# A change to a kernel

A Trainium2 kernel in Tile. Each change is traced through the code before it is run; then its result is given, and at the end why.

## The inputs

From the reference program:

~~~python
D_MODEL = 1024
BATCH = 1
SEQ = 256
DEPTH = 1
ATTN_HEADS = 8
HEAD_DIM = 64
ATTN_W = ATTN_HEADS * HEAD_DIM
MOBA_BLOCK = 256
MOBA_TOPK = 3
Q_CHUNK = 64
POOL_GROUPS = 4
POOL_GROUP_W = 128
POOL_W = POOL_GROUPS * POOL_GROUP_W
POOL_WINDOWS = (2, 4, 8, 16)
NUM_BUCKETS = 32
MAX_DISTANCE = 128
D_FF = 2816
CONV_W = 3
EPS = 1e-6
IN_W = 3 * ATTN_W + POOL_W + 2 * D_MODEL
DEPTH_2 = 2
N_MIXERS = 2
A_Q_HEADS = D_MODEL // HEAD_DIM
A_KV_HEADS = A_Q_HEADS // 4
A_GROUP = A_Q_HEADS // A_KV_HEADS
WINDOW = 128
B_HEADS = D_MODEL // HEAD_DIM
BLOCK = 128
REL_BUCKETS = 32
REL_MAX_DIST = 128
FORGET_BIAS_INIT = 2.0
N_A_LAYERS = (DEPTH_2 + 1) // 2
N_B_LAYERS = DEPTH_2 // 2
A_IN = (A_Q_HEADS + 2 * A_KV_HEADS) * HEAD_DIM
B_IN = 3 * B_HEADS * HEAD_DIM + B_HEADS
_drawn_inputs = setup_inputs
def setup_inputs(seed=0):
    out = dict(first_inputs(seed))
    for name, value in second_inputs(seed + 1).items():
        if name != "x":
            out[name + "_2"] = value
    return out
def setup_inputs(seed=0):
    import zlib
    import numpy as np
    out = dict(_drawn_inputs(seed))
    spreads = {}
    factors = {'ada_b': 3.575,
     'norm1_g': 8.0,
     'q_norm_g': 8.0,
     'k_norm_g': 8.0,
     'rel_bias': 8.0,
     'pool_scale': 8.0,
     'w_branch_attn': 6.409,
     'norm2_g': 8.0,
     'conv_b': 8.0,
     'norm_g_2': 7.436,
     'swa_q_g_2': 8.0,
     'swa_k_g_2': 8.0,
     'swa_sink_2': 64.0,
     'fox_b_f_2': 28.769,
     'fox_q_g_2': 8.0,
     'fox_k_g_2': 8.0}
    for name, (base, spread) in spreads.items():
        noise = np.random.default_rng([zlib.crc32(name.encode()), seed]).standard_normal(out[name].shape)
        drawn = base * np.exp(spread * noise) if base else spread * noise
        out[name] = __import__('jax').numpy.asarray(drawn.astype(out[name].dtype))
    for name, factor in factors.items():
        out[name] = (out[name] * factor).astype(out[name].dtype)
    return out
~~~

## The kernel

This version passes the check below. Parts that the changes do not touch are left out, as marked.

~~~python
from collections import deque
from contextlib import ExitStack
import numpy as np
import concourse.bass as bass
from concourse import mybir
F32 = mybir.dt.float32
F32R = mybir.dt.float32r
AF = mybir.ActivationFunctionType
ALU = mybir.AluOpType
AX = mybir.AxisListType
P = 128
S = 256
D = 1024
KT = 8
DFF = 2816
FT = 22
EPS = 1e-6
NEG = -1e30
W1 = S + 2
RING = 6
UNITS = 5
POOL_WINDOWS = (2, 4, 8, 16)
_SM = [
# ... lines 24 to 27 left out
_CS = [("ident", 128), ("flip", 128), ("tri", 256), ("mask", 256), ("inv", 64)]
_OH = 766
def _cols(spec):
    at, out = 0, {}
    for n, w in spec:
        out[n] = (at, at + w)
        at += w
    return out, at
SMC, NSM = _cols(_SM)
CSC, NCS = _cols(_CS)
class K:
    def __init__(self, ctx, tc, a, out):
        self.tc, self.nc, self.a, self.out = tc, tc.nc, a, out
        ctx.enter_context(tc.manual_schedule())
        PS = bass.MemoryType.PSUM
        ep = lambda name, bufs=1, **k: ctx.enter_context(tc.tile_pool(name=name, bufs=bufs, **k))
# ... lines 44 to 50 left out
        self.ps = ep("ps", space=PS)
# ... lines 52 to 57 left out
        self.used = 0
        self.ready = deque()
        self.side = deque()
        self.pairs = deque()
# ... lines 62 to 66 left out
        self.quiet = False
# ... lines 68 to 70 left out
    def add_w(self, src, cols, cuts):
        self.items.append(dict(kind="w", src=src, cols=cols, cuts=cuts))
    def add_ada(self, pair, k, mode):
        self.items.append(dict(kind="ada", src=self.a["ada1" if pair < 3 else "ada2"][pair if pair < 3 else pair - 3, k],
                               cols=2048, pair=pair, k=k, mode=mode))
    def pump(self):
        while self.n_dma < len(self.items) and (self.n_dma < RING or self.items[self.n_dma - RING].get("done")):
            it = self.items[self.n_dma]
            if self.n_dma in self.hooks:
                self.hooks.pop(self.n_dma)()
            t = self.wr.tile([P, 2048], F32, name=f"w{self.n_dma}", tag="w")
            self.nc.sync.dma_start(t[:, : it["cols"]], it["src"])
            it["tile"] = t
            self.n_dma += 1
    def prep_one(self, force=False):
# ... lines 86 to 104 left out
        hi = self.sp.tile([P, 1024], F32R, name=f"h{self.n_unit}", tag="uh")
        lo = self.sp.tile([P, 1024], F32R, name=f"l{self.n_unit}", tag="ul")
# ... lines 107 to 116 left out
    def low_halves(self):
        todo, self.lows = self.lows, []
        for lo, src, hi, it in todo:
            self.nc.vector.tensor_tensor(lo, src, hi.bitcast(F32), op=ALU.subtract)
            it["done"] = True
    def prep(self, n=1):
        self.low_halves()
        while n and self.prep_one():
            self.low_halves()
            n -= 1
    def unit(self):
        while not self.ready:
            assert self.prep_one(True), "the stream stands still"
        if len(self.lows) >= len(self.ready):
            self.low_halves()
        return self.ready.popleft()
    def tick(self, last=False):
        self.aux_step()
        if not (last or self.quiet):
            self.low_halves()
            self.prep_one()
        self.credit = self.credit + self.rate if self.side else 0.0
        while self.credit >= 1:
            self.credit -= 1
            self.side_step()
    def side_step(self):
        while self.side:
            try:
                next(self.side[0])
                return True
            except StopIteration:
                self.side.popleft()
        return False
    def aux_step(self):
        for g in list(self.aux):
            if next(g, self) is self:
                self.aux.remove(g)
    def flush_side(self):
        while self.aux or self.side:
            self.aux_step()
            self.side_step()
    def soon(self, g):
        if next(g, self) is not self:
            self.aux.append(g)
    def run_deferred(self, now=False):
        todo, self.deferred = self.deferred, []
        for it in todo:
            it[0] -= 1
            if it[0] < 0 or now:
                it[1]()
            else:
                self.deferred.append(it)
    def sm(self, name, j=0, w=1):
        lo = SMC[name][0] + j
        return self.smt[:, lo : lo + w]
    def cs(self, name, lo=0, hi=None):
        b, e = CSC[name]
        return self.cst[:, b + lo : e if hi is None else b + hi]
    def ptile(self, tag, bufs=1, cols=512, name=None):
        return self.ps.tile([P, cols], F32, name=name or tag, tag=tag, bufs=bufs)
    def mm(self):
        t = self.ps.tile([P, 2, 512], F32, name="mm", tag="mm", bufs=2)
        return t[:, :, :S], [t[:, 0, :S], t[:, 1, :S]]
    def mm_wide(self):
        t = self.ps.tile([P, 2, 512], F32, name="mm", tag="mm", bufs=2)
        return t, [t[:, 0, :W1], t[:, 1, :W1]]
    def wtile(self, shape, tag, bufs, dt=F32):
        return self.wk.tile(shape, dt, name=tag, tag=tag, bufs=bufs)
    def split(self, hi, lo, src):
        self.nc.scalar.copy(hi, src)
        self.soon(self.low(hi, lo, src))
    def low(self, hi, lo, src):
        yield
        self.nc.vector.tensor_tensor(lo, src, hi.bitcast(F32), op=ALU.subtract)
# ... lines 191 to 228 left out
    def ada_done(self, p):
        nc = self.nc
        st = self.pair[p]
        if st["acc"]:
# ... lines 233 to 236 left out
            if st["part"]:
                nc.vector.tensor_tensor(self.modacc, ps, self.modacc, op=ALU.add)
        else:
            ps = st["pe"]
        tr = self.wtile([P, 512], "qn", 2)
        nc.vector.transpose(tr, self.modacc if st["part"] else ps)
        mod = self.cp.tile([P, 16], F32, name=f"mod{p}", tag=f"mod{p}")
        bias = self.sm("adab", p * 16, 16) if p < 3 else self.sm("adab2", (p - 3) * 16, 16)
        nc.vector.tensor_tensor(mod, tr.rearrange("p (b j) -> p b j", j=32)[:, :, 0], bias, op=ALU.add)
        for i in range(2):
            v = 2 * p + i
            m = mod[:, 8 * i : 8 * i + 8]
            if p < 3:
                what, g = ["b", "a", "g", "b", "a", "g"][v], [0, 0, 0, 1, 1, 1][v]
                key = ("one", g)
                ng = self.sm("n1g" if g == 0 else "n2g", 0, 8)
                half = False
            else:
                v -= 6
                l, m3, j = v // 9, (v % 9) // 3, v % 3
                what, key = "bag"[j], (l, m3)
                ng = self.sm("ng2", (3 * l + m3) * 8, 8)
                half = m3 != 1
            if what == "a":
                g32 = self.cp.tile([P, 8], F32, name=f"g32{p}", tag=f"g32{p}{i}")
                nc.vector.tensor_scalar(g32, ng, 32.0, None, op0=ALU.mult)
                nc.vector.scalar_tensor_tensor(m, m, 1.0, g32, op0=ALU.add, op1=ALU.mult)
            elif what == "g" and half:
                nc.vector.tensor_scalar(m, m, 0.5, None, op0=ALU.mult)
            self.mods[key + (what,)] = m
    def square(self, n):
        nc = self.nc
        sq = self.wtile([P, S], "sq", 3)
        nc.scalar.activation(sq, self.x[n], AF.Square)
        if n == 0:
            self.nacc = self.wtile([P, S], "nacc", 1)
            self.sq0 = sq
        elif n == 1:
            nc.vector.tensor_tensor(self.nacc, self.sq0, sq, op=ALU.add)
        else:
            nc.vector.tensor_tensor(self.nacc, self.nacc, sq, op=ALU.add)
    def factor(self, n):
        nc = self.nc
        a = self.mods[self.key + ("a",)][:, n : n + 1]
        hh, hl = self.hs[n]
        nc.scalar.activation(hh[:, :S], self.x[n], AF.Identity, scale=a)
        nc.vector.scalar_tensor_tensor(hl[:, :S], self.x[n], a, hh[:, :S].bitcast(F32), op0=ALU.mult, op1=ALU.subtract)
    def fresh(self, key):
        nc = self.nc
        self.key = key
        hh = self.hp.tile([P, KT, W1], F32R, name="hh", tag="hh")
        hl = self.hp.tile([P, KT, W1], F32R, name="hl", tag="hl")
        self.hs = [(hh[:, n], hl[:, n]) for n in range(KT)]
        b = self.mods[key + ("b",)].unsqueeze(2).broadcast_to([P, KT, 2])
        nc.scalar.copy(hh[:, :, S:], b)
        nc.vector.tensor_tensor(hl[:, :, S:], b, hh[:, :, S:].bitcast(F32), op=ALU.subtract)
    def warm(self):
        self.nc.scalar.activation(self.junk, self.ones[:, :1], AF.Abs_reciprocal_sqrt)
    def rstd(self):
        nc = self.nc
        eps = 1024 * EPS
        ss = self.ptile("S", 2)[:, :S]
        nc.tensor.matmul(ss, self.ones, self.nacc, start=True, stop=True)
        y = self.wtile([P, S], "ny", 1)
        nc.scalar.activation(y, ss, AF.Abs_reciprocal_sqrt, bias=self.eps)
        t = self.wtile([P, S], "nu", 1)
        nc.vector.scalar_tensor_tensor(t, y, -0.5, y, op0=ALU.mult, op1=ALU.mult)
        nc.vector.scalar_tensor_tensor(t, ss, eps, t, op0=ALU.add, op1=ALU.mult)
        nc.vector.scalar_tensor_tensor(y, t, 1.5, y, op0=ALU.add, op1=ALU.mult)
        return y
    def norm(self, y, lo=0, hi=KT):
        nc = self.nc
        a, b = self.mods[self.key + ("a",)], self.mods[self.key + ("b",)]
        ts = {}
        for n in range(lo, hi + 1):
            if n < hi:
                ts[n] = self.wtile([P, S], "nt", 3)
                nc.vector.scalar_tensor_tensor(ts[n], self.x[n], a[:, n : n + 1], y, op0=ALU.mult, op1=ALU.mult)
                nc.scalar.activation(self.hs[n][0][:, :S], ts[n], AF.Identity, bias=b[:, n : n + 1])
            if n > lo:
                m = n - 1
                nc.vector.scalar_tensor_tensor(self.hs[m][1][:, :S], ts[m], b[:, m : m + 1], self.hs[m][0][:, :S].bitcast(F32),
                                               op0=ALU.add, op1=ALU.subtract)
        self.h = [(u[:, :S], v[:, :S]) for u, v in self.hs]
    def first(self, i):
        self.run_deferred()
        wide, outs = self.mm_wide()
        if i == 0:
            self.prep(1)
        self.ws(outs, self.hs[:4], stop=False)
        hi, lo, n = self.unit()
        self.ws(outs, self.hs[4:6], start=False, stop=False, unit=(hi[:, :512], lo[:, :512], 512), used=0)
        if i == 0:
            self.y = self.rstd()
            self.prep(1)
        self.ws(outs, self.hs[6:], start=False, unit=(hi[:, 512:], lo[:, 512:], 512))
        if i == 1:
            self.norm(self.y)
            self.quiet = False
        z = self.wtile([P, 2, S], "qn", 2)
        bw = self.wtile([P, 2], "bw", 2)
        self.nc.vector.tensor_copy(bw, wide[:, :, S])
        self.nc.vector.tensor_tensor(z, wide[:, :, :S], self.y.unsqueeze(1).broadcast_to([P, 2, S]), op=ALU.mult)
        return z, bw
    def ws(self, outs, xs, start=True, stop=True, wide=256, unit=None, base=0, used=1):
        hi, lo, n = unit or self.unit()
        rows = n // wide
        assert rows == len(xs)
        for r in range(rows):
            xh, xl = xs[r]
            for j, o in enumerate(outs):
                c = r * wide + base + j * P
                a, z = start and r == 0, stop and r == rows - 1
                self.nc.tensor.matmul(o, hi[:, c : c + P], xh, start=a, stop=False)
                self.nc.tensor.matmul(o, hi[:, c : c + P], xl, start=False, stop=False)
                self.nc.tensor.matmul(o, lo[:, c : c + P], xh, start=False, stop=z)
            if r == rows - 1:
                self.used += used
            self.tick(stop and r == rows - 1)
    def xs(self, outs, xs, start=True, stop=True):
        hi, lo, n = self.unit()
        rows = n // 256
        for r in range(rows):
            xh, xl = xs[r]
            wh, wl = hi[:, r * 256 : r * 256 + 256], lo[:, r * 256 : r * 256 + 256]
            for j, o in enumerate(outs):
# ... lines 363 to 367 left out
            if r == rows - 1:
                self.used += 1
            self.tick(stop and r == rows - 1)
    def proj(self, how):
        self.run_deferred()
        both, outs = self.mm()
        how(outs, self.h[:4], stop=False)
        how(outs, self.h[4:], start=False)
        return both
    def ffn(self, gate, after, conv=False):
        nc = self.nc
        ar = [self.ar.tile([P, 8, 2, S], F32R, name=f"g{i}", tag=f"ar{i}") for i in range(3)]
        gh = lambda i: (ar[i // 8][:, i % 8, 0, :], ar[i // 8][:, i % 8, 1, :])
        for i in range(FT):
            if i < 2:
                self.soon((self.conv_act if conv else self.act)(i, gh(i), *self.first(i)))
            else:
                self.soon((self.conv_act if conv else self.act)(i, gh(i), self.proj(self.ws)))
        for j in range(4):
            _, outs = self.mm()
            us = [4, 4, 4, 4, 3, 3]
            at = 0
            for n, u in enumerate(us):
                if n % 2 == 0:
                    self.run_deferred()
                xs = [gh(at + q) for q in range(u)]
                at += u
                if n < 5:
                    self.ws(outs, xs, start=n == 0, stop=False)
                else:
                    self.quiet = j == 3
                    self.ws(outs, xs, start=False)
                    self.resid(outs, j, gate)
                    after(j)
    def act(self, i, dst, z, bw=None):
        nc = self.nc
        s = self.wtile([P, 384], "p", 6)[:, :S]
        if bw is None:
            nc.scalar.activation(s, z[:, 0], AF.Silu)
        else:
            nc.scalar.activation(s, z[:, 0], AF.Silu, bias=bw[:, 0:1])
        yield
        if bw is None:
            nc.vector.tensor_tensor(s, s, z[:, 1], op=ALU.mult)
        else:
            nc.vector.scalar_tensor_tensor(s, z[:, 1], bw[:, 1:2], s, op0=ALU.add, op1=ALU.mult)
        yield
        nc.scalar.copy(dst[0], s)
        yield
        nc.vector.tensor_tensor(dst[1], s, dst[0].bitcast(F32), op=ALU.subtract)
    def conv_act(self, i, dst, z, bw=None):
        nc = self.nc
        if bw is not None:
            for j in range(2):
                nc.scalar.activation(z[:, j], z[:, j], AF.Identity, bias=bw[:, j : j + 1])
        ys = []
        for j in range(2):
            u = j * FT + i
            y = self.wtile([P, 384], "p", 6)[:, :S]
            nc.scalar.activation(y, z[:, j], AF.Identity, bias=self.sm("cb", u), scale=self.sm("cw", 3 * u + 2))
            ys.append(y)
        yield
        for j in range(2):
            w = self.sm("cw", 3 * (j * FT + i), 3)
            for d in (1, 2):
                nc.vector.scalar_tensor_tensor(ys[j][:, d:], z[:, j, : S - d], w[:, 2 - d : 3 - d], ys[j][:, d:],
                                               op0=ALU.mult, op1=ALU.add)
        yield
        yield
# ... lines 437 to 439 left out
        yield
        nc.vector.tensor_tensor(s, s, v, op=ALU.mult)
        yield
        nc.scalar.copy(dst[0], s)
        yield
        nc.vector.tensor_tensor(dst[1], s, dst[0].bitcast(F32), op=ALU.subtract)
    def resid(self, outs, j, gate):
        g = self.mods[gate]
        for i in range(2):
            n = 2 * j + i
            self.nc.vector.scalar_tensor_tensor(self.x[n], outs[i], g[:, n : n + 1], self.x[n], op0=ALU.mult, op1=ALU.add)
    def to_norm(self, key):
        def f(j):
            if j == 0:
                self.fresh(key)
            if j == 1:
                self.warm()
            for n in (2 * j, 2 * j + 1):
                self.square(n)
            for n in (2 * j, 2 * j + 1):
                self.factor(n)
        return f
    def to_out(self, j):
        for n in (2 * j, 2 * j + 1):
            self.nc.sync.dma_start(self.out[n * P : n * P + P, :], self.x[n])
    def qk(self, both, dst, gains, then=None, by="ident"):
        nc = self.nc
        sq = self.wtile([P, 2, 256], "qn", 2)
        nc.scalar.activation(sq, both, AF.Square)
        yield
        r = self.wtile([P, 8], "r8", 2)
        nc.vector.tensor_reduce(r, sq.rearrange("p t (h d) -> p (t h) d", d=64), axis=AX.X, op=ALU.add)
        nc.vector.tensor_scalar(r, r, 64 * EPS, None, op0=ALU.add)
        nc.gpsimd.tensor_tensor(r, r, self.mhalf, op=ALU.pow)
        yield
        yield
        yield
        qn = self.wtile([P, 2, 256], "qn", 2)
        for t in range(2):
            nc.vector.tensor_tensor(qn[:, t].rearrange("p (h d) -> p h d", d=64), both[:, t].rearrange("p (h d) -> p h d", d=64),
                                    r[:, 4 * t : 4 * t + 4].unsqueeze(2).broadcast_to([P, 4, 64]), op=ALU.mult)
        yield
        yield
        yield
        yield
        ps = self.ptile("T")
        for j in range(2):
            for t in range(2):
                nc.tensor.transpose(ps[:, j * 256 + t * P : j * 256 + t * P + P], qn[:, t, j * P : j * P + P], self.cs(by))
        for d, g in zip(dst, gains):
            nc.scalar.activation(d, ps.rearrange("p (j s) -> p j s", j=2), AF.Identity, scale=g)
        if then is not None:
            then()
    def attend(self, pairs):
        self.pairs.extend(pairs)
        if not self.side:
            self.side.append(self.heads())
    def heads(self):
        one = two = None
        while self.pairs or one or two:
            pr = self.pairs.popleft() if self.pairs else None
            if pr is not None:
                self.scores(pr)
            if one is not None:
                self.scale(one)
            if pr is not None or one is not None:
                yield
            if pr is not None:
                self.soften(pr)
            if two is not None:
                self.turn(two, 0)
            if pr is not None or two is not None:
                yield
            if two is not None:
                self.turn(two, 1)
                yield
                self.values(two)
                self.n_done += 1
                yield
            one, two = pr, one
    def need(self, n):
        while self.n_done < n:
            self.aux_step()
            self.side_step()
        while self.aux:
            self.aux_step()
    def scores(self, pr):
        nc = self.nc
        pr["s"] = []
        for i in range(2):
            ps = self.ptile("S", 2)
            nc.tensor.matmul(ps[:, 0:128], pr["qT"][:, 0:128], pr["kz"][i][:, 0:128], start=True, stop=True, skip_group_check=True)
            nc.tensor.matmul(ps[:, 128:384], pr["qT"][:, 128:256], pr["kz"][i], start=True, stop=True, skip_group_check=True)
            pr["s"].append(ps)
    def soften(self, pr):
        nc = self.nc
        st = self.wtile([P, 3, 2, 2], "st", 4)
        pr["st"], pr["p"] = st, []
        sink = pr.get("sink")
        for i in range(2):
            ps = pr["s"][i]
            p = self.wtile([P, 384], "p", 6)
            b0, b1 = pr["bias"][i](p)
            init = 3e38 if sink is None else self.nsink[:, sink[i] : sink[i] + 1]
            nc.vector.tensor_tensor_reduce(p[:, 0:128], ps[:, 0:128], b0, -1.0, init, ALU.add, ALU.min, st[:, 0, i, 0:1])
            nc.vector.tensor_tensor_reduce(p[:, 128:384], ps[:, 128:384], b1, -1.0, init, ALU.add, ALU.min, st[:, 0, i, 1:2])
            pr["p"].append(p)
            if sink is not None:
                nc.vector.tensor_scalar(st[:, 2, i], st[:, 0, i], self.sm("sink", sink[i]), None, op0=ALU.add)
        for i, p in enumerate(pr["p"]):
            for j, c in enumerate((slice(0, 128), slice(128, 384))):
                nc.scalar.activation(p[:, c], p[:, c], AF.Exp, bias=st[:, 0, i, j : j + 1], scale=-1.0, accum_out=st[:, 1, i, j : j + 1])
        if sink is not None:
            nc.scalar.activation(st[:, 2], st[:, 2], AF.Exp)
    def scale(self, pr):
        nc = self.nc
        st = pr["st"]
        if pr.get("sink") is not None:
            nc.vector.tensor_tensor(st[:, 1], st[:, 1], st[:, 2], op=ALU.add)
        nc.vector.reciprocal(st[:, 1], st[:, 1])
        for i, p in enumerate(pr["p"]):
            nc.vector.tensor_scalar(p[:, 0:128], p[:, 0:128], st[:, 1, i, 0:1], None, op0=ALU.mult)
            nc.vector.tensor_scalar(p[:, 128:384], p[:, 128:384], st[:, 1, i, 1:2], None, op0=ALU.mult)
    def turn(self, pr, i):
        nc = self.nc
        p = pr["p"][i]
        ps = self.ptile("T")
        for j in range(3):
            nc.tensor.transpose(ps[:, j * P : j * P + P], p[:, j * P : j * P + P], self.cs(pr["by"]))
        pt = self.wtile([P, 384], "pt", 2)
        nc.scalar.copy(pt, ps[:, :384])
        pr.setdefault("pt", []).append(pt)
    def values(self, pr):
        nc = self.nc
        o = self.ptile("O")
        for i in range(2):
            nc.tensor.matmul(o[64 * i : 64 * i + 64, 0:256], pr["v"][i][:, 0], pr["pt"][i][:, 0:256],
                             start=True, stop=False, skip_group_check=True)
        for i in range(2):
            nc.tensor.matmul(o[64 * i : 64 * i + 64, 128:256], pr["v"][i][:, 1], pr["pt"][i][:, 256:384],
                             start=False, stop=True, skip_group_check=True)
        self.split(*pr["dst"], o[:, :S])
    def toeplitz(self, rel, rows, oh, name):
        nc = self.nc
        h = rel.shape[-1]
        ps = self.ptile("T")
        nc.tensor.matmul(ps[:h, :383], rel[:33], oh[:33], start=True, stop=True)
        t = self.wtile([P, 384], "pt", 2)
        nc.vector.tensor_copy(t[:h, :383], ps[:h, :383])
        scr = self.dr.tile([h, 383], F32, name=name)
        nc.gpsimd.dma_start(scr, t[:h, :383])
        return scr
    def load_bias(self, dst, scr, h):
        s = scr[:]
        self.nc.gpsimd.dma_start(dst, bass.AP(tensor=s.tensor, offset=s.offset, ap=[[1, P], [383, h], [1, S]]))
    def setup(self):
        nc, a = self.nc, self.a
        cp = self.cp
        self.smt = cp.tile([P, NSM], F32, name="smt")
        nc.sync.dma_start(self.smt, a["small"])
        self.x = []
        xt = self.xp.tile([P, KT, S], F32, name="xt")
        nc.sync.dma_start(xt, a["x"])
        self.x = [xt[:, n, :] for n in range(KT)]
        self.cst = cp.tile([P, NCS], F32, name="cst")
        self.ones = cp.tile([P, P], F32, name="ones")
        nc.vector.memset(self.ones, 1.0)
        self.mhalf = cp.tile([P, 8], F32, name="mhalf")
        nc.vector.memset(self.mhalf, -0.5)
        self.eps = cp.tile([P, 1], F32, name="eps")
        nc.vector.memset(self.eps, 1024 * EPS)
        self.junk = cp.tile([P, 1], F32, name="junk")
        self.acc = cp.tile([P, 2048], F32, name="acc")
        self.modacc = cp.tile([P, 512], F32, name="modacc")
        self.cact = cp.tile([P, 16], F32, name="cact")
        nc.scalar.activation(self.cact, self.sm("c", 0, 16), AF.Silu)
        self.crep = []
        for i in range(2):
            t = cp.tile([P, 8, 32], F32, name=f"crep{i}")
            nc.vector.tensor_copy(t, self.cact[:, 8 * i : 8 * i + 8].unsqueeze(2).broadcast_to([P, 8, 32]))
            self.crep.append(t)
        self.nsink = cp.tile([P, 16], F32, name="nsink")
        nc.vector.tensor_scalar(self.nsink, self.sm("sink", 0, 16), -1.0, None, op0=ALU.mult)
        self.kg = {}
        for n in ("kg", "skg", "fkg"):
            t = cp.tile([P, 2], F32, name=f"{n}2")
# ... lines 626 to 630 left out
    def load_consts(self):
        nc = self.nc
        nc.sync.dma_start(self.cst, self.a["consts"])
        self.oh = self.ar.tile([P, _OH], F32, name="oh", tag="ar0")
        nc.sync.dma_start(self.oh[:33], self.a["onehot"])
    def biases(self):
        self.scr1 = self.toeplitz(self.sm("rb", 0, 8), 33, self.oh[:, 0:383], "scr1")
        self.scr2 = self.toeplitz(self.sm("rb2", 0, 16), 33, self.oh[:, 383:766], "scr2")
    def block1_mixer(self, key, gate, after):
        nc = self.nc
        ar1 = self.ar.tile([P, 16, S], F32R, name="b1b", tag="ar1")
        at = [(ar1[:, 2 * i], ar1[:, 2 * i + 1]) for i in range(4)]
        pl = [(ar1[:, 8 + 2 * i], ar1[:, 9 + 2 * i]) for i in range(4)]
        ar2 = self.ar.tile([P, 16, S], F32, name="b1c", tag="ar2")
        for g in range(2):
# ... lines 646 to 648 left out
            self.soon(self.qk(self.proj(self.xs), [qT], [self.sm("qg")], by="flip"))
            self.soon(self.qk(self.proj(self.xs), kz, [self.kg["kg"][:, s : s + 1] for s in range(2)]))
            if g == 0:
                self.biases()
                ar0 = self.ar.tile([P, 16, S], F32, name="b1a", tag="ar0")
                sga, sgp, bt = ar0[:, 0:8], ar0[:, 8:16], ar0[:, 8:16]
                self.load_bias(bt, self.scr1, 8)
            self.tokens(v)
            pairs = []
            for j in range(2):
                hs = [4 * g + 2 * j + s for s in range(2)]
                pairs.append(dict(
                    qT=qT[:, j], kz=[kz[s][:, j] for s in range(2)],
                    v=[v[:, :, (2 * j + s) * 64 : (2 * j + s) * 64 + 64] for s in range(2)],
                    bias=[lambda p, h=h: (bt[:, h, 128:256], bt[:, h, 0:256]) for h in hs],
                    dst=at[2 * g + j], by="flip"))
            self.attend(pairs)
        ext = [self.wtile([P, 16 + S], "sq", 3) for i in range(2)]
        for e in ext:
            nc.vector.memset(e[:, :16], 0.0)
        for i in range(2):
            outs = self.proj(self.ws)
            self.soon(self.pool(outs, i, ext, pl))
        self.rate = 1.0
        for i in range(4):
            outs = self.proj(self.ws)
            if i == 0:
                self.flush_side()
            nc.scalar.activation(sga[:, 2 * i : 2 * i + 2], outs, AF.Sigmoid)
        for i in range(4):
            outs = self.proj(self.ws)
            nc.scalar.activation(sgp[:, 2 * i : 2 * i + 2], outs, AF.Sigmoid)
        self.flush_side()
        mt = self.ar.tile([P, 2, 8, S], F32R, name="b1m", tag="ar2")
        m = [(mt[:, 0, i], mt[:, 1, i]) for i in range(8)]
        for ch in range(2):
            for src, gt in ((at, sga), (pl, sgp)):
                for np_ in range(2):
                    self.run_deferred()
                    both, outs = self.mm()
                    self.ws(outs, src)
                    n = slice(ch * 4 + np_ * 2, ch * 4 + np_ * 2 + 2)
                    nc.vector.tensor_tensor(gt[:, n], both, gt[:, n], op=ALU.mult)
                    if gt is sgp:
                        nc.vector.tensor_tensor(sga[:, n], sga[:, n], sgp[:, n], op=ALU.add)
                        self.split(mt[:, 0, n], mt[:, 1, n], sga[:, n])
        self.mix_out(m, gate, after, 0)
    def pool(self, outs, i, ext, pl):
        nc = self.nc
        for j in range(2):
            g = 2 * i + j
            w = POOL_WINDOWS[g]
            pt = self.wtile([P, S], "nt", 3)
            nc.scalar.copy(pt, outs[:, j])
            nc.scalar.copy(ext[0][:, 16:], outs[:, j])
            cur, d = 0, 1
            while d < w:
                nc.vector.tensor_tensor(ext[1 - cur][:, 16:], ext[cur][:, 16:], ext[cur][:, 16 - d : 16 - d + S], op=ALU.add)
                cur, d = 1 - cur, 2 * d
            e = ext[cur]
            z = self.wtile([P, S], "ny", 1)
            nc.vector.scalar_tensor_tensor(z, e[:, 16:], 1.0 / w, pt, op0=ALU.mult, op1=ALU.subtract)
            f = self.wtile([P, 16], "f16", 2)
            nc.vector.tensor_tensor(f, e[:, 16:32], self.cs("inv", 16 * g, 16 * g + 16), op=ALU.mult)
            nc.vector.tensor_tensor(z[:, :16], f, pt[:, :16], op=ALU.subtract)
            yield
            yield
            yield
            ps = self.ptile("T")
            nc.tensor.matmul(ps[:, :S], self.sm("poolw", 128 * g, 128), z, start=True, stop=True)
            t = self.wtile([P, S], "nu", 1)
            nc.scalar.activation(t, ps[:, :S], AF.Identity, scale=self.sm("psc", g))
            self.split(*pl[g], t)
            yield
    def tokens(self, v):
        self.nc.scalar.copy(v, self.proj(self.xs))
    def turned(self, i, then):
        nc = self.nc
        z, bw = self.first(i)
        def rest():
            for j in range(2):
                nc.scalar.activation(z[:, j], z[:, j], AF.Identity, bias=bw[:, j : j + 1])
            yield
            yield
            ps = self.ptile("T").rearrange("p (t c) -> p t c", t=2)
            for j in range(2):
                for t in range(2):
                    nc.tensor.transpose(ps[:, t, j * P : j * P + P], z[:, j, t * P : t * P + P], self.cs("ident"))
            yield from then(ps)
        self.soon(rest())
    def keep(self, v):
        def f(ps):
            self.nc.scalar.copy(v, ps)
            yield
        return f
    def mix_out(self, at, gate, after, late=8):
        self.rate = 1.0
        outs = {}
        for j in (2, 3, 0, 1):
            self.run_deferred()
            outs[j] = self.mm()[1]
            self.need(min(late, 3))
            self.ws(outs[j], at[0:3], stop=False)
            self.need(min(late, 6))
            self.ws(outs[j], at[3:6], start=False, stop=j > 1)
            if j > 1:
                self.resid(outs[j], j, gate)
        self.flush_side()
        for j in range(4):
            if j % 2 == 0:
                hi, lo, n = self.unit()
            if j > 1:
                outs[j] = self.mm()[1]
            c = slice(512 * (j % 2), 512 * (j % 2) + 512)
            self.quiet = j == 3
            self.ws(outs[j], at[6:], start=j > 1, unit=(hi[:, c], lo[:, c], 512), used=j % 2)
            self.resid(outs[j], j, gate)
            after(j)
    def swa_mixer(self, gate, after):
        bt = self.ar.tile([P, 16, S], F32, name="swab", tag="ar0")
        self.load_bias(bt, self.scr2, 16)
        ar1 = self.ar.tile([P, 16, S], F32R, name="swaa", tag="ar1")
        at = [(ar1[:, 2 * i], ar1[:, 2 * i + 1]) for i in range(8)]
        ar2 = self.ar.tile([P, 16, S], F32, name="swac", tag="ar2")
        kz = [ar2[:, 2 * s : 2 * s + 2] for s in range(2)]
        v = ar2[:, 4:6]
        self.rate, self.n_done = 1.15, 0
        self.turned(0, lambda ps: self.qk(ps, kz, [self.kg["skg"][:, s : s + 1] for s in range(2)]))
        for i in range(4):
            qT = ar2[:, 6 + 2 * (i % 3) : 8 + 2 * (i % 3)]
            pairs = []
            for j in range(2):
                hs = [8 * (i // 2) + 4 * s + 2 * (i % 2) + j for s in range(2)]
                kv = [2 * (i // 2) + s for s in range(2)]
                pairs.append(dict(
                    qT=qT[:, j], kz=[kz[s][:, i // 2] for s in range(2)],
                    v=[v[:, :, u * 64 : u * 64 + 64] for u in kv],
                    bias=[lambda p, h=h: (bt[:, h, 128:256], bt[:, h, 0:256]) for h in hs],
                    sink=hs, dst=at[2 * i + j], by="flip"))
            norm = lambda ps, qT=qT, pairs=pairs: self.qk(ps, [qT], [self.sm("sqg")], by="flip", then=lambda: self.attend(pairs))
            if i == 0:
                self.turned(1, norm)
                self.tokens(v)
            else:
                self.soon(norm(self.proj(self.xs)))
        self.mix_out(at, gate, after)
    def fox_gates(self, o, fb, fq):
        nc = self.nc
        x = self.wtile([P, S], "ny", 1)[:16]
        nc.scalar.activation(x, o[:16], AF.Identity, bias=self.sm("fb")[:16])
        e = self.wtile([P, S], "nu", 1)[:16]
        nc.vector.scalar_tensor_tensor(e, x, -1.0, x, op0=ALU.mult, op1=ALU.max)
        nc.scalar.activation(e, e, AF.Exp, scale=-1.0)
        nc.scalar.activation(e, e, AF.Ln, bias=self.ones[:16, :1])
        yield
        nc.vector.scalar_tensor_tensor(x, x, 0.0, e, op0=ALU.min, op1=ALU.subtract)
        yield
        ps = self.ptile("T")
        for t in range(2):
            nc.tensor.transpose(ps[:, 16 * t : 16 * t + 16], x[:, t * P : t * P + P], self.cs("ident", 0, 16)[:16])
        lf = self.wtile([P, 2, 16], "lf", 1)
        nc.vector.tensor_copy(lf, ps[:, :32].rearrange("p (t h) -> p t h", t=2))
        yield
        tri = self.cs("tri")
        ps = self.ptile("T")
        nc.tensor.matmul(ps[:16, :S], lf[:, 0], tri, start=True, stop=False, skip_group_check=True)
        nc.tensor.matmul(ps[:16, P:S], lf[:, 1], tri[:, :P], start=False, stop=True, skip_group_check=True)
        nf = self.wtile([P, S], "nt", 3)[:16]
        nc.vector.tensor_scalar(nf, ps[:16, :S], -1.0, None, op0=ALU.mult)
        scr = self.dr.tile([16, S], F32, name="scrf")
        nc.gpsimd.dma_start(scr, nf)
        s = scr[:]
        nc.gpsimd.dma_start(fb, bass.AP(tensor=s.tensor, offset=s.offset, ap=[[0, P], [S, 16], [1, S]]))
        yield
        ps = self.ptile("T")
        nc.tensor.matmul(ps[:, 0:16], tri[:, :P], lf[:, 0], start=True, stop=True, skip_group_check=True)
        nc.tensor.matmul(ps[:, 16:32], self.ones, lf[:, 0], start=True, stop=False, skip_group_check=True)
        nc.tensor.matmul(ps[:, 16:32], tri[:, :P], lf[:, 1], start=False, stop=True, skip_group_check=True)
        nc.vector.tensor_copy(fq, ps[:, :32].rearrange("p (t h) -> p t h", t=2))
    def fox_bias(self, d, h, fb, fq):
        nc = self.nc
        mask = self.cs("mask")
        nc.vector.scalar_tensor_tensor(d[:, 0:128], fb[:, h, 0:128], fq[:, 0, h : h + 1], mask[:, 128:256], op0=ALU.add, op1=ALU.add)
        nc.vector.scalar_tensor_tensor(d[:, 128:384], fb[:, h], fq[:, 1, h : h + 1], mask, op0=ALU.add, op1=ALU.add)
        return d[:, 0:128], d[:, 128:384]
    def fox_mixer(self, gate, after):
        fb = self.ar.tile([P, 16, S], F32, name="foxb", tag="ar0")
        ar1 = self.ar.tile([P, 16, S], F32R, name="foxa", tag="ar1")
        at = [(ar1[:, 2 * i], ar1[:, 2 * i + 1]) for i in range(8)]
        ar2 = self.ar.tile([P, 16, S], F32, name="foxc", tag="ar2")
        fq = self.wtile([P, 2, 16], "fq", 1)
        self.rate, self.n_done = 0.5, 0
        for g in range(4):
            b = 8 * (g % 2)
            qT, v = ar2[:, b : b + 2], ar2[:, b + 6 : b + 8]
            kz = [ar2[:, b + 2 + 2 * s : b + 4 + 2 * s] for s in range(2)]
            pairs = []
            for j in range(2):
                hs = [4 * g + 2 * j + s for s in range(2)]
                pairs.append(dict(
                    qT=qT[:, j], kz=[kz[s][:, j] for s in range(2)],
                    v=[v[:, :, (2 * j + s) * 64 : (2 * j + s) * 64 + 64] for s in range(2)],
                    bias=[lambda p, h=h: self.fox_bias(p, h, fb, fq) for h in hs],
                    dst=at[2 * g + j], by="ident"))
            norms = [lambda ps, qT=qT: self.qk(ps, [qT], [self.sm("fqg")]),
                     lambda ps, kz=kz, pairs=pairs: self.qk(ps, kz, [self.kg["fkg"][:, s : s + 1] for s in range(2)],
                                                            then=lambda: self.attend(pairs))]
            if g == 0:
                for i in range(2):
                    self.turned(i, norms[i])
                self.run_deferred()
                o = self.mm()[1][0]
                self.ws([o], self.h, wide=P)
                self.soon(self.fox_gates(o, fb, fq))
            else:
                for f in norms:
                    self.soon(f(self.proj(self.xs)))
            self.tokens(v)
        self.mix_out(at, gate, after)
FULL = [0, 1024, 2048]
def stream(k, a):
    def up(t):
        return [(t[i], 2048, FULL) for i in range(FT)]
    def down(t):
        return [(t[j, :, lo * 256 : hi * 256], (hi - lo) * 256, [0, (hi - lo) * 128, (hi - lo) * 256])
                for j in range(4) for lo, hi in ((0, 8), (8, 16), (16, 22))]
    def whole(t, n):
        return [(t[i], 2048, FULL) for i in range(n)]
    def out(t):
        return [(t[:, c : c + 1536], 1536, [0, 768, 1536]) for c in range(0, 6144, 1536)] + [(t[:, 6144:], 2048, FULL)]
    br = [(a[n][c], 2048, FULL) for c in range(2) for n in ("wba", "wbp")]
    fox = whole(a["fox_in"], 12)
    phases = [
        (whole(a["w_in"], 16) + br + out(a["w_out"]), [(16, 6, 22, "ve")]),
        (up(a["w_up"]) + down(a["w_down"]), [(8, 3, 19, "pe"), (9, 24, 33, "ve")]),
        (up(a["w13"][0]) + down(a["w2"][0]), [(8, 4, 20, "ve"), (9, 22, 32, "ve")]),
        (whole(a["swa_in"], 6) + out(a["swa_out"]), [(6, 3, 9, "pe")]),
        (up(a["w13"][1]) + down(a["w2"][1]), [(8, 4, 20, "ve"), (9, 22, 32, "ve")]),
        (up(a["w13"][2]) + down(a["w2"][2]), [(6, 4, 20, "ve"), (9, 22, 32, "ve")]),
        (fox[:2] + [(a["fox_f"], 1024, [0, 1024])] + fox[2:] + out(a["fox_out"]), []),
        (up(a["w13"][3]) + down(a["w2"][3]), []),
    ]
    todo = deque((p, q) for p in range(1, 12) for q in range(8))
    for q in range(8):
        k.add_ada(0, q, "pe")
    for ws, parts in phases:
        at = {}
        for n, lo, hi, mode in parts:
            for r in range(n):
                at.setdefault(lo + int(r * (hi - lo) / n), []).append(mode)
        for c, w in enumerate(ws):
            for mode in at.get(c, []):
                k.add_ada(*todo.popleft(), mode)
            k.add_w(*w)
    assert not todo
    its = k.items
    for i, it in enumerate(its):
        if it["kind"] == "ada":
            nx = its[i + 1] if i + 1 < len(its) else {}
            it["last"] = not (nx.get("kind") == "ada" and nx["mode"] == it["mode"] and nx["pair"] == it["pair"])
def body(tc, a, out, stop=99):
    with ExitStack() as ctx:
# ... lines 911 to 921 left out
        for _ in range(7):
# ... lines 923 to 925 left out
        k.norm(y)
        nxt = lambda i, key: k.to_out if stop == i else k.to_norm(key)
        k.block1_mixer(N1, N1 + ("g",), nxt(0, N2))
        if stop == 0:
            return
        k.ffn(N2 + ("g",), nxt(1, (0, 0)), conv=True)
        if stop == 1:
            return
# ... lines 934 to 949 left out
def _bucket(dist):
    n = np.maximum(dist, 0)
    nf = np.maximum(n, 1).astype(np.float32)
    large = 16 + (np.log(nf / np.float32(16)) / np.float32(np.log(8.0)) * np.float32(16)).astype(np.int32)
    return np.where(n < 16, n, np.minimum(large, 31))
def _lay(i):
    f = lambda n: np.asarray(i[n])
    vec = lambda v: v.reshape(-1, P).T
    rep = lambda v: np.tile(v.reshape(-1), 2).reshape(P, 1)
    def cols(w):
        r, n = w.shape
        return np.ascontiguousarray(w.reshape(r // P, P, n // 256, 256).transpose(2, 1, 0, 3)).reshape(n // 256, P, r * 2)
    def out(w):
        a = w.reshape(8, P, 4, 256)
        c = lambda j, lo, hi: a[lo:hi, :, j].transpose(1, 0, 2).reshape(P, -1)
        return np.concatenate([c(j, 0, 6) for j in (2, 3, 0, 1)] + [c(j, 6, 8) for j in range(4)], axis=1)
    def up(w):
        return np.ascontiguousarray(w.reshape(8, P, 2, FT, P).transpose(3, 1, 0, 2, 4)).reshape(FT, P, 2048)
    def branch(w):
        return np.ascontiguousarray(w.reshape(4, P, 2, 2, 256).transpose(2, 1, 3, 0, 4)).reshape(2, P, 2048)
    def ada(w):
        v = w.shape[1] // D
        return w.reshape(8, P, v // 2, 2, 8, 4, 32).transpose(2, 0, 1, 5, 3, 4, 6)
# ... lines 973 to 998 left out
    sm = np.zeros((P, NSM), np.float32)
    def put(n, v):
        lo, hi = SMC[n]
        sm[: v.shape[0], lo:hi] = v
# ... lines 1003 to 1026 left out
        lo, hi = CSC[n]
# ... lines 1028 to 1036 left out
def kernel(**inputs):
    import concourse.bacc as _bacc
    import concourse.tile as _tile
    from concourse.bass_utils import run_bass_kernel_spmd as _run
    nc = _bacc.Bacc("TRN2", target_bir_lowering=False, num_devices=1)
    lay = _lay(inputs)
    a = {n: nc.dram_tensor(f"in_{n}", v.shape, F32, kind="ExternalInput").ap() for n, v in lay.items()}
    out = nc.dram_tensor("out_0_dram", (D, S), F32, kind="ExternalOutput").ap()
    with _tile.TileContext(nc) as tc:
        body(tc, a, out)
    r = _run(nc, [{f"in_{n}": v for n, v in lay.items()}], core_ids=[0])
    return np.ascontiguousarray(r.results[0]["out_0_dram"].T).reshape(1, S, D)
~~~

## The check

Each version is built for the chip and then run in the instruction-level simulator with its race detector on. The run must end, and the outputs must be finite and agree with the reference within bounds. A version can fail by a data race, a semaphore race, a deadlock, NaN or inf, wrong values, a read of memory that it has not written, or a refusal by the build. The simulator fills memory that was never written with NaN and refuses most reads of bytes that still belong to an earlier tile. Tile gives a tile its slot at its first write; tiles of one tag take their slots in the order in which the code first writes them, while other ready work may be reordered; a deadlock over slots is found when the kernel is built.

## Change 1, to the kernel above

~~~diff
--- before.py
+++ after.py
@@ -318,25 +318,33 @@
                 nc.vector.scalar_tensor_tensor(self.hs[m][1][:, :S], ts[m], b[:, m : m + 1], self.hs[m][0][:, :S].bitcast(F32),
                                                op0=ALU.add, op1=ALU.subtract)
         self.h = [(u[:, :S], v[:, :S]) for u, v in self.hs]
-    def first(self, i):
+    def first(self, i, flags=False):
         self.run_deferred()
         wide, outs = self.mm_wide()
         if i == 0:
             self.prep(1)
-        self.ws(outs, self.hs[:4], stop=False)
-        hi, lo, n = self.unit()
-        self.ws(outs, self.hs[4:6], start=False, stop=False, unit=(hi[:, :512], lo[:, :512], 512), used=0)
+        if flags:
+            hi, lo, n = self.unit()
+            w, outs, m = P, outs[:1], 1
+            a, b = (hi[:, :768], lo[:, :768], 768), (hi[:, 768:], lo[:, 768:], 256)
+            self.ws(outs, self.hs[:6], stop=False, unit=a, used=0, wide=P)
+        else:
+            self.ws(outs, self.hs[:4], stop=False)
+            hi, lo, n = self.unit()
+            w, m = 2 * P, 2
+            a, b = (hi[:, :512], lo[:, :512], 512), (hi[:, 512:], lo[:, 512:], 512)
+            self.ws(outs, self.hs[4:6], start=False, stop=False, unit=a, used=0)
         if i == 0:
             self.y = self.rstd()
             self.prep(1)
-        self.ws(outs, self.hs[6:], start=False, unit=(hi[:, 512:], lo[:, 512:], 512))
+        self.ws(outs, self.hs[6:], start=False, unit=b, wide=w)
         if i == 1:
             self.norm(self.y)
             self.quiet = False
         z = self.wtile([P, 2, S], "qn", 2)
         bw = self.wtile([P, 2], "bw", 2)
-        self.nc.vector.tensor_copy(bw, wide[:, :, S])
-        self.nc.vector.tensor_tensor(z, wide[:, :, :S], self.y.unsqueeze(1).broadcast_to([P, 2, S]), op=ALU.mult)
+        self.nc.vector.tensor_copy(bw[:, :m], wide[:, :m, S])
+        self.nc.vector.tensor_tensor(z[:, :m], wide[:, :m, :S], self.y.unsqueeze(1).broadcast_to([P, m, S]), op=ALU.mult)
         return z, bw
     def ws(self, outs, xs, start=True, stop=True, wide=256, unit=None, base=0, used=1):
         hi, lo, n = unit or self.unit()
@@ -464,11 +472,13 @@
             self.nc.sync.dma_start(self.out[n * P : n * P + P, :], self.x[n])
     def qk(self, both, dst, gains, then=None, by="ident"):
         nc = self.nc
-        sq = self.wtile([P, 2, 256], "qn", 2)
-        nc.scalar.activation(sq, both, AF.Square)
+        sq = [self.wtile([P, S], "sq", 3) for t in range(2)]
+        for t in range(2):
+            nc.scalar.activation(sq[t], both[:, t], AF.Square)
         yield
         r = self.wtile([P, 8], "r8", 2)
-        nc.vector.tensor_reduce(r, sq.rearrange("p t (h d) -> p (t h) d", d=64), axis=AX.X, op=ALU.add)
+        for t in range(2):
+            nc.vector.tensor_reduce(r[:, 4 * t : 4 * t + 4], sq[t].rearrange("p (h d) -> p h d", d=64), axis=AX.X, op=ALU.add)
         nc.vector.tensor_scalar(r, r, 64 * EPS, None, op0=ALU.add)
         nc.gpsimd.tensor_tensor(r, r, self.mhalf, op=ALU.pow)
         yield
@@ -729,7 +739,10 @@
             for j in range(2):
                 nc.scalar.activation(z[:, j], z[:, j], AF.Identity, bias=bw[:, j : j + 1])
             yield
-            yield
+            while self.quiet:
+                yield
+            for _ in range(12 * i):
+                yield
             ps = self.ptile("T").rearrange("p (t c) -> p t c", t=2)
             for j in range(2):
                 for t in range(2):
@@ -792,10 +805,13 @@
             else:
                 self.soon(norm(self.proj(self.xs)))
         self.mix_out(at, gate, after)
-    def fox_gates(self, o, fb, fq):
-        nc = self.nc
-        x = self.wtile([P, S], "ny", 1)[:16]
-        nc.scalar.activation(x, o[:16], AF.Identity, bias=self.sm("fb")[:16])
+    def fox_gates(self, z, bw, fb, fq):
+        nc = self.nc
+        x = z[:16, 0]
+        nc.vector.tensor_tensor(bw[:16, :1], bw[:16, :1], self.sm("fb")[:16], op=ALU.add)
+        nc.scalar.activation(x, x, AF.Identity, bias=bw[:16, :1])
+        while self.quiet:
+            yield
         e = self.wtile([P, S], "nu", 1)[:16]
         nc.vector.scalar_tensor_tensor(e, x, -1.0, x, op0=ALU.mult, op1=ALU.max)
         nc.scalar.activation(e, e, AF.Exp, scale=-1.0)
@@ -854,12 +870,9 @@
                      lambda ps, kz=kz, pairs=pairs: self.qk(ps, kz, [self.kg["fkg"][:, s : s + 1] for s in range(2)],
                                                             then=lambda: self.attend(pairs))]
             if g == 0:
-                for i in range(2):
-                    self.turned(i, norms[i])
-                self.run_deferred()
-                o = self.mm()[1][0]
-                self.ws([o], self.h, wide=P)
-                self.soon(self.fox_gates(o, fb, fq))
+                self.soon(self.fox_gates(*self.first(0, True), fb, fq))
+                self.turned(1, norms[0])
+                self.soon(norms[1](self.proj(self.xs)))
             else:
                 for f in norms:
                     self.soon(f(self.proj(self.xs)))
@@ -885,7 +898,7 @@
         (whole(a["swa_in"], 6) + out(a["swa_out"]), [(6, 3, 9, "pe")]),
         (up(a["w13"][1]) + down(a["w2"][1]), [(8, 4, 20, "ve"), (9, 22, 32, "ve")]),
         (up(a["w13"][2]) + down(a["w2"][2]), [(6, 4, 20, "ve"), (9, 22, 32, "ve")]),
-        (fox[:2] + [(a["fox_f"], 1024, [0, 1024])] + fox[2:] + out(a["fox_out"]), []),
+        ([(a["fox_f"], 1024, [0, 1024])] + fox + out(a["fox_out"]), []),
         (up(a["w13"][3]) + down(a["w2"][3]), []),
     ]
     todo = deque((p, q) for p in range(1, 12) for q in range(8))
~~~

### Trace

Step 1. Hunks in order.
- `first(i, flags=False)`: the flags branch uses one 1024-column unit as 768 + 256, `wide=P`, one bank of the "mm" pair, and writes `z[:, :1]` and `bw[:, :1]`.
- `qk`: the squares move from one "qn" tile (2 slots) to two "sq" tiles (3 slots), and the reduction splits in two.
- `turned.rest`: holds while `self.quiet`, then yields `12 * i` times before taking "T".
- `fox_gates`: takes z and bw from `first`, puts x in `z[:16, 0]`, adds fb into bw, and holds while quiet.
- `fox_mixer` g == 0: gates first, then `turned(1, norms[0])` (queries), then `norms[1]` (keys, with `attend`) on a plain `proj`.
- `stream`: `fox_f` moves to the head of the fox phase.

Step 2. Do the new `first` shapes agree? `hi[:, :768]` with n=768, wide=128 gives rows=6 = len(hs[:6]). `hi[:, 768:]` with 256 gives rows=2 = len(hs[6:]). Columns run 0..767, then 0..255 of the second view. `used` rises by 0 and then 1 for the one unit. `outs[:1]` is bank 0 only, with start at row 0 of the first call and stop at the last row of the second. The reads `wide[:, :1, S]` and `wide[:, :1, :S]` are columns 0..256, all written because xh is W1=258 wide. Closed.

Step 3. Does the stream match consumption? `fox_f` is one unit (cuts [0, 1024]), then the 12 fox items give 24 units of 1024. `first(0, True)` takes 1, `first(1)` takes 2, the key projection 2, tokens 2. The weights stay q, k, v in order. The inside of `prep_one` is left out; nothing printed changes its counts. Closed.

Step 4. Gate arithmetic: z = y·(xaW), bw = bW, then bw + fb is the bias of the Identity activation. That equals hW + fb. The operands `bw[:16, :1]` and `fb[:16]` are SBUF, both starting at partition 0. Legal.

Step 5. Run the aux generators after `first(1)` returns, where `self.quiet = False`. Call the gate generator G, the delayed query generator R and the key generator K. `soon(rest())` runs the two bias activations and stops at the first yield. Then `proj(self.xs)` gives two `xs` calls of 4 rows, each row one `tick`, so 8 ticks.
- Tick 1: G leaves the quiet loop, takes "nu", does Exp and Ln. R passes `while self.quiet` and yields number 1 of 12.
- Tick 2: G forms x.
- Tick 3: G transposes x through "T" and copies lf.
- Tick 4: G does the cumulative sum in "T", nf and the DMAs.
- Tick 5: G takes "T" again, copies fq, and ends.
- Tick 8: R is at its yield 8.
The "nu" tile follows rstd's t, whose reads are over. z0 is last read at tick 3. These close.

Step 6. After tick 8, K starts with its squares and stops at its first yield. `tokens(v)` then projects, ticks 9 to 16; aux order is R, K.
- Tick 9: R yield 9. K reduces and does pow, yields.
- Ticks 10, 11: K's other two waits.
- Tick 12: R yield 12. K writes its "qn" tile, the third of the tag; z0 is free. K yields the first of four.
- Tick 13: R takes "T", transposes z1, enters `qk` and squares from "T". K second yield.
- Tick 14: R reduces, pow. K third.
- Tick 15: R waits. K fourth.
- Tick 16: R waits (third). K resumes at `ps = self.ptile("T")`, transposes, writes kz, and calls `then()`.
- Tick 17: R writes its "qn" tile, reading `both`, which is its "T" tile.
- Tick 21: R takes "T" and only then writes qT through `nc.scalar.activation(d, ...)`.

Step 7. Is the overlap on "T" at tick 16 a cycle? "T" has one slot; K's transposes wait for R's product of tick 17. Between them VectorE gets nothing that needs those transposes: tick 16 is `last`, so there is no `low_halves` or `prep_one`, and the next row's tick begins with `aux_step`. The product needs r (tick 14) and the "qn" slot of z1, released by tick 13's transposes. With engines running independently, VectorE can do the product and free "T". If the builder's manual schedule were totally ordered, this would be a slot deadlock; the printed lines do not show that. Possible, not certain.

Step 8. Who writes qT before the scores read it? K's `then` is `self.attend(pairs)`, and these pairs name `qT=qT[:, j]`. In the old order the keys were the later generator, so the queries were finished before it. Now K ends at tick 16 and R at tick 21. At tick 16 `attend` puts `heads()` in `side`, and the same tick sets credit to 0.5 (rate 0.5). At tick 17 credit is 1.0, `side_step` runs, and `heads` calls `self.scores(pr)`:
`nc.tensor.matmul(ps[:, 0:128], pr["qT"][:, 0:128], ...)`.
qT is `ar2[:, 0:2]` of the new tile "foxc". Up to there only kz (`ar2[:, 2:6]`) and v (`ar2[:, 6:8]`) have been written. The write of `ar2[:, 0:2]` comes four ticks later in the code, so automatic dependencies see no earlier writer for this read and can only order the later write after it. No wait protects it.

Step 9. Could something delay the scores? `need` is reached only in `mix_out`; `heads` tests nothing about qT. `credit` starts at 0.0 because `side` was empty, and even so gets only one tick of delay. The second pair's `scores` come at the next pair of ticks in `heads`, third side step, tick 21; by then aux_step runs first, so it could be covered. The first pair is not.

Step 10. The swa mixer: `turned(0)` is the keys, with no extra delay, and `turned(1)` carries `attend` and ends last. The keys finish first there, so its order holds. K-side squares use "sq": at most two generators overlap, with tick 9's reduction freeing K's two tiles before R's squares at tick 13. Closed.

Step 11. Weighing. The first fox pair's score matmul must read qT bytes of "foxc" that no instruction has written under that tile, on any order that keeps the written dependencies. The single "T" slot is a lesser risk that could show as a build deadlock if the order is total. The forecast is a read of unwritten or another tile's memory.

Verdict before the run: it reads memory that it has not written, or goes out of bounds (chance of passing: 5 in 100).

### Result

The version read memory that it had not written, or went out of bounds.

~~~text
RuntimeError: Attempt to read data for sbuf tensor foxc_12567 (id: 1431) accessed memory that's potentially conflicting with
  - g2_10334 (line 387, 
~~~

## Trying a fix

Step 8 found it: scores read `foxc` columns at `qT` before any write, so bytes last held by `g2` were read (the message is cut after line 387). Queries must finish before `attend`; a fox delay of 5 achieves this and also removes step 7's overlap on "T".

~~~diff
--- before.py
+++ after.py
@@ -733,5 +733,5 @@
     def tokens(self, v):
         self.nc.scalar.copy(v, self.proj(self.xs))
-    def turned(self, i, then):
+    def turned(self, i, then, wait=12):
         nc = self.nc
         z, bw = self.first(i)
@@ -742,5 +742,5 @@
             while self.quiet:
                 yield
-            for _ in range(12 * i):
+            for _ in range(wait * i):
                 yield
             ps = self.ptile("T").rearrange("p (t c) -> p t c", t=2)
@@ -872,5 +872,5 @@
             if g == 0:
                 self.soon(self.fox_gates(*self.first(0, True), fb, fq))
-                self.turned(1, norms[0])
+                self.turned(1, norms[0], 5)
                 self.soon(norms[1](self.proj(self.xs)))
             else:
~~~

The gates leave "T" at tick 5. Queries take it at tick 6, multiply at 10 and write `qT` at 14; keys take it at 16 and then attend, so scores at 17 have a writer. "qn" reuses z0 at 10 and z1 at 12, both already free. The swa mixer keeps its delay of 12. Left-out stream code and faults behind this one remain risks, but the pass is more likely than not. Chance of passing: 77 in 100.

The patched version passed the check.

The run confirms that the first fox scores now have written operands. The patch cures the fault: queries write `qT` at tick 14, before the keys attend at 16. It gives up seven of the twelve fox waits. No chip run was made, and removing the "T" overlap was not tested alone. The order still rests on tick counts: `attend` itself checks neither operand, in `swa_mixer` as well, where the default delay stays.

## Why change 1 failed

The rule comes from the code: `attend` queues the scores for a later side step, and each pair's scores must follow the writes of its `qT` and `kz` in the code. Calling `attend` after both writes ensures this. It is sufficient rather than necessary, so the fix's "Queries must finish before `attend`" is stricter than the rule. Tile can order a read only after writers that precede it in the code. In the first kernel the queries were `turned(0)` and the keys `turned(1)`, so the generator that called `attend` ended last. A chip would be harmed too, since the first pair's scores would use leftover data (not run).

The trace in hindsight. The forecast was right. Step 8 decided it, on step 6's count, and a recount gives the same ticks; side steps at 17, 19 and 21 support step 9's account of the second pair. Step 3 notes that `prep_one` is left out but needs only the printed unit counts. Step 7 left a build deadlock over the single "T" slot open. The failing version likely got past the build, since its error is a refused read, so no such cycle showed. The patched version removes that overlap, so its pass says nothing more about it.

To carry over. When a change reorders or delays generators that share one completion callback, count which finishes last, and check that the callback's first reader follows every operand's write.
